# A change to a kernel

A Trainium2 kernel in raw Bass. Each change is traced through the code before it is run; then its result is given, and at the end why.

## The inputs

From the reference program:

~~~python
D_MODEL = 1024
BATCH = 1
SEQ = 1024
DEPTH = 1
DEC_BATCH = 8
DEC_SEQ = 4
PAST_LEN = 8192
PAGE_SIZE = 128
SSM_D_INNER = 1536
SSM_HEAD_DIM = 64
SSM_HEADS = SSM_D_INNER // SSM_HEAD_DIM
SSM_GROUPS = 4
SSM_HEADS_PER_GROUP = SSM_HEADS // SSM_GROUPS
SSM_STATE = 128
SSM_CONV = 4
SSM_CHUNK = 128
SSM_CONV_DIM = SSM_D_INNER + 2 * SSM_GROUPS * SSM_STATE
GM_WIDTH = 512
GM_GROUPS = 4
GM_GROUP_DIM = GM_WIDTH // GM_GROUPS
GM_CHUNK = 128
IN_DIM = SSM_D_INNER + SSM_CONV_DIM + SSM_HEADS + 2 * GM_WIDTH
MEM_LEN = 256
MEM_HEADS = 4
MEM_HEAD_DIM = D_MODEL // MEM_HEADS
MOE_GROUPS = 4
MOE_EXPERTS_PER_GROUP = 4
MOE_EXPERTS = MOE_GROUPS * MOE_EXPERTS_PER_GROUP
MOE_TOP_K = 2
MOE_D_FF = 512
MOE_BLOCK = 128
NORM_EPS = 1e-6
kernel_name = 'hybrid_ssd_gmlp_hmoe_decode_step'
~~~

The reference program's inputs, by name, type and shape:

~~~text
x_prompt: float32 [1, 1024, 1024]
x_sample: float32 [8, 4, 1024]
mem_prompt: float32 [1, 256, 1024]
state_ssm: float32 [1, 8, 24, 64, 128]
state_conv: float32 [1, 8, 3, 2560]
cache_mem_k: float32 [1, 8, 256, 4, 256]
cache_mem_v: float32 [1, 8, 256, 4, 256]
norm_mix: float32 [1, 1024]
w_in: float32 [1, 1024, 5144]
conv_w: float32 [1, 4, 2560]
conv_b: float32 [1, 2560]
dt_bias: float32 [1, 24]
a_log: float32 [1, 24]
d_skip: float32 [1, 24]
ssm_norm: float32 [1, 1536]
w_a_proj: float32 [1, 1536, 1024]
gm_ln_g: float32 [1, 512]
gm_ln_b: float32 [1, 512]
gm_ws: float32 [1, 4, 128, 128]
gm_bs: float32 [1, 4, 128]
w_b_proj: float32 [1, 512, 1024]
w_gate: float32 [1, 1024, 2048]
b_gate: float32 [1, 2048]
w_out: float32 [1, 1024, 1024]
norm_mem: float32 [1, 1024]
norm_memkv: float32 [1, 1024]
w_mem_q: float32 [1, 1024, 1024]
w_mem_k: float32 [1, 1024, 1024]
w_mem_v: float32 [1, 1024, 1024]
w_mem_o: float32 [1, 1024, 1024]
norm_ffn: float32 [1, 1024]
w_router_group: float32 [1, 1024, 4]
b_router_group: float32 [1, 4]
w_router_expert: float32 [1, 1024, 16]
b_router_expert: float32 [1, 4, 4]
w_expert_gate: float32 [1, 16, 1024, 512]
w_expert_up: float32 [1, 16, 1024, 512]
w_expert_down: float32 [1, 16, 512, 1024]
norm_final: float32 [1024]
~~~

## The kernel

This version passes the check below. Parts that the changes do not touch are left out, as marked.

~~~python
from contextlib import ExitStack
import numpy as np
import concourse.bass as bass
import concourse.mybir as mybir
from concourse.alu_op_type import AluOpType as ALU
ACT = mybir.ActivationFunctionType
AX = mybir.AxisListType.X
F32 = mybir.dt.float32
I32 = mybir.dt.int32
U32 = mybir.dt.uint32
F32R = mybir.dt.float32r
P = 128
# ... lines 13 to 15 left out
NB, LS = 8, 4
NS = NB * LS
T = SEQ + NS
# ... lines 19 to 22 left out
H, HD, G, R, N = 24, 64, 4, 6, 128
DI = H * HD
GW = R * HD
CONV = 4
CD = DI + 2 * G * N
CF = CD // P
XF = DI // P
GM = 512
GMF = GM // P
ML, MH, MD = 256, 4, 256
# ... lines 33 to 47 left out
    def __init__(self, eng, sem, base=0):
        self.eng, self.sem, self.base, self.n = eng, sem, base, 0
# ... lines 50 to 53 left out
def mid(ap, n):
    return ap.unsqueeze(1).to_broadcast([ap.shape[0], n, ap.shape[1]])
def last(ap, n):
    return ap.unsqueeze(2).to_broadcast([ap.shape[0], ap.shape[1], n])
# ... lines 58 to 75 left out
    def sem(self, name):
        s = self.nc.alloc_semaphore(name)
        self.sems.append(s)
        return s
# ... lines 80 to 86 left out
def stage_constants(g):
    nc, d = g.nc, g.d
    ps = g.psum
    with ExitStack() as ctx:
# ... lines 91 to 119 left out
        def _(pool):
# ... lines 121 to 124 left out
            nc.gpsimd.memset(g.rowmask[:], 1.0).then_inc(s_one, 1)
# ... lines 126 to 133 left out
            sel(g.colmask[:], g.colmask[:], [[-LS, NB], [1, NS]], ALU.is_ge, 0.0, 0, 0).then_inc(s_msk, 1)
            sel(g.rowmask[:], g.rowmask[:], [[-LS, NB]], ALU.is_ge, 0.0, 0, 1).then_inc(s_msk, 1)
# ... lines 136 to 142 left out
        def _(pe):
# ... lines 144 to 146 left out
            nc.tensor.transpose(ps[:, 1, 0:VEC_B], vb[:], g.ident[0:VEC_B, 0:VEC_B]).then_inc(s_tr, 1)
            for f in range(CF):
                tr = nc.tensor.transpose(ps[:, 2, f * 3 * NB:(f + 1) * 3 * NB], sc[:, f * P:(f + 1) * P],
                                         g.ident[0:3 * NB, 0:3 * NB])
            tr.then_inc(s_tr2, 1)
# ... lines 152 to 156 left out
        def _(dve):
# ... lines 158 to 163 left out
            nc.vector.tensor_copy(g.cst[:].rearrange("p f r -> p (f r)"), ps[:, 2, 0:CF * 3 * NB]).then_inc(s_ev, 1)
def stage_norm(g, tag, x, gain, dst, tiles, x_dram=None, rows_dram=None):
    nc, ps = g.nc, g.psum
    RING = 3
    assert tiles % RING == 0 or tiles < RING
    ring = min(RING, tiles)
    with ExitStack() as ctx:
# ... lines 171 to 203 left out
        def _(pool):
# ... lines 205 to 207 left out
            nc.gpsimd.tensor_scalar(ms[:], ss[:], 1.0 / D, EPS, ALU.mult, ALU.add).then_inc(s_ms, 1)
# ... lines 209 to 217 left out
        def _(act):
# ... lines 219 to 226 left out
            for t in range(tiles):
# ... lines 228 to 232 left out
                nc.scalar.activation(xn[:, q, :], x[:, t, :], ACT.Copy, scale=rstd[:, t:t + 1]).then_inc(s_xn, 1)
        @block.tensor
        def _(pe):
            for t in range(tiles):
# ... lines 237 to 240 left out
                for k in range(DK):
                    tr = nc.tensor.transpose(ps[:, 2 * q + k // 4, (k % 4) * P:(k % 4 + 1) * P],
                                             xn[:, q, k * P:(k + 1) * P], g.ident[:])
                tr.then_inc(s_tr, 1)
# ... lines 245 to 267 left out
def stage_rows(g):
    nc, ps, hT = g.nc, g.psum, g.R2T
# ... lines 270 to 272 left out
    with ExitStack() as ctx:
# ... lines 274 to 327 left out
        def _(pe):
            for j in range(NZ + 1):
                for c in range(NT):
# ... lines 331 to 343 left out
                    if n == NT:
                        pe.wait_ge(s_dte, 2)
                        for t in range(NT):
                            tr = nc.tensor.transpose(ps[:, 6, t * H:(t + 1) * H], dtT[:, t * P:(t + 1) * P],
                                                     g.ident[0:H, 0:H])
                        tr.then_inc(s_dt, 1)
# ... lines 350 to 366 left out
        def _(act):
            def softplus():
# ... lines 369 to 371 left out
                nc.scalar.activation(t1[:], t1[:], ACT.Exp, scale=-1.0).then_inc(s_act, 1)
# ... lines 373 to 380 left out
            def w_high(j):
                act.wait_ge(s_w[j % 2], 16 * (j // 2 + 1))
                for p in range(PW):
# ... lines 384 to 387 left out
                    nc.scalar.activation(piece(wh, p), raw(j, p), ACT.Copy).then_inc(s_wh, 1)
            def high(c):
                nc.scalar.activation(tile(hh, c), tile(hT, c), ACT.Copy).then_inc(s_hh, 1)
# ... lines 391 to 394 left out
            nc.scalar.activation(wdth[:], wdt[:], ACT.Copy).then_inc(s_dh, 1)
# ... lines 396 to 419 left out
        def _(dve):
# ... lines 421 to 424 left out
            def low(c):
                dve.wait_ge(s_hh, c + 1)
                nc.vector.tensor_tensor(tile(hl, c), tile(hT, c), tile(hh, c).bitcast(F32), ALU.subtract).then_inc(s_hl, 1)
# ... lines 428 to 468 left out
            for c in range(NT):
# ... lines 470 to 472 left out
                nc.vector.tensor_tensor(g.v[:, c, :], g.v[:, c, :], g.lnb[:], ALU.add).then_inc(s_vo, 1)
        @block.gpsimd
        def _(pool):
            pool.wait_ge(s_vm, NT)
            nc.gpsimd.tensor_scalar(rs[:], mv[:, :, 1], 1.0, EPS, ALU.mult, ALU.add).then_inc(s_vm, 1)
# ... lines 478 to 495 left out
def stage_turned(g):
    nc, ps = g.nc, g.psum
# ... lines 498 to 502 left out
    with ExitStack() as ctx:
# ... lines 504 to 516 left out
        s_st = g.sem("t_state_in")
# ... lines 518 to 545 left out
        def _(pe):
# ... lines 547 to 556 left out
            pe.wait_ge(s_ls, CF + 2)
            for r in range(3):
                if r:
                    pe.wait_ge(s_le, r)
                for k in range(8 if r < 2 else 4):
                    f = 8 * r + k
                    tr = nc.tensor.transpose(ps[0:27, 6 + k // 4, (k % 4) * P:(k % 4 + 1) * P],
                                             g.lasts[:, f, :], g.ident[:])
                tr.then_inc(s_lt, 1)
        @block.scalar
        def _(act):
            act.sem_inc(s_pf, 2)
            def high(f, n, q):
                act.wait_ge(s_w[q], n * 16)
                nc.scalar.activation(wh[:, q], w[:, q], ACT.Copy).then_inc(s_wh, 1)
# ... lines 572 to 594 left out
            for f in range(GMF):
                act.wait_ge(s_mm, CF + f + 1)
# ... lines 597 to 612 left out
            act.wait_ge(s_co, CF + 2)
            act.wait_ge(s_ls, CF + 2)
# ... lines 615 to 619 left out
            for q in range(2):
                act.wait_ge(s_sto[q], 16 * (CF // 2))
                act.wait_ge(s_gst[q], 16 * (GF // 2))
        @block.vector
        def _(dve):
            nc.vector.memset(cb[:, :, 0:CONV - 1], 0.0).then_inc(s_z, 1)
            dve.sem_inc(s_co, 2)
            dve.sem_inc(s_wl, 2)
# ... lines 628 to 632 left out
            with dve.Fori(0, CF // 2) as i:
                for q in range(2):
# ... lines 635 to 637 left out
                    dve.wait_ge(s_st, f + 1)
# ... lines 639 to 658 left out
        def _(pool):
            pool.sem_inc(s_ls, 2)
            with pool.Fori(0, CF // 2) as i:
                for q in range(2):
                    f = i * 2 + q
                    pool.wait_ge(s_co, f + 1)
                    nc.gpsimd.tensor_copy(sample_view(cb[:, q, :], 0, CONV - 1),
                                          g.cst[:, f, :].rearrange("p (b j) -> p b j", j=CONV - 1)).then_inc(s_st, 1)
# ... lines 667 to 670 left out
def stage_gmlp(g):
    nc, ps, d = g.nc, g.psum, g.d
    with ExitStack() as ctx:
# ... lines 674 to 699 left out
        def _(pe):
            pe.wait_ge(s_w, 16)
            for gg in range(G):
                tr = nc.tensor.transpose(ps[:, 0, gg * P:(gg + 1) * P], wr[:, gg, :], g.ident[:])
            tr.then_inc(s_tr, 1)
# ... lines 705 to 718 left out
        def _(dve):
# ... lines 720 to 723 left out
            nc.vector.tensor_tensor(ws[:], ws[:], mid(g.btri[:], G), ALU.mult).then_inc(s_wT, 1)
            for c in range(NT):
# ... lines 726 to 729 left out
                if c < NC:
                    nc.vector.tensor_tensor(s, src, g.bs[:], ALU.add).then_inc(s_sb, 1)
# ... lines 732 to 740 left out
def stage_ssd(g):
    nc, ps = g.nc, g.psum
    XW = R * HD
    TX, YO, RB, YD, ST, YT = 0, 1, 3, 5, 6, 7
    gain = VEC["ssm_norm"]
    STEPS = NC * G
    with ExitStack() as ctx:
# ... lines 748 to 753 left out
        xdd = g.sb("s_xdd", [P, 2, XW], ctx=ctx)
# ... lines 755 to 759 left out
        yn = g.sb("s_yn", [P, 2, XW], ctx=ctx)
        junk = g.sb("s_junk", [P, XW], ctx=ctx)
        h = g.sb("s_h", [P, G, XW], ctx=ctx)
# ... lines 763 to 766 left out
        s_tx, s_yo, s_rb, s_yd, s_st, s_yt = (g.sem("s_" + x) for x in (
# ... lines 768 to 772 left out
        s_xdd, s_hd, s_y3, s_yz, s_ms, s_rs, s_dtc = (g.sem("s_" + x) for x in (
            "xdd", "h_decayed", "y3", "yz", "mean", "rstd", "dta_chunk"))
        s_rl = g.sem("s_differences")
        s_ht, s_ho = g.sem("s_h_turned"), g.sem("s_h_rows_ready")
        block = ctx.enter_context(nc.Block("ssd"))
        def before(c, gg, k, first, do):
            if gg >= k:
                do(c, gg - k)
            elif not first:
                do(c - 1, gg - k + G)
# ... lines 783 to 786 left out
        def chunks(eng, body):
            body(0, True, False)
            with eng.Fori(1, NC - 1) as c:
# ... lines 790 to 792 left out
        def _(sp):
            def load(c, gg):
                x = g.x_scr[c].rearrange("p f t -> p f t")
                sp.dma_start(xin[:, gg, 0:3, :], x[:, 3 * gg:3 * gg + 3, :]).then_inc(s_in[gg], 16)
                sp.dma_start(xin[:, gg, 3:5, :], x[:, XF + gg:CF:G, :]).then_inc(s_in[gg], 16)
            def load_z(c, gg):
                sp.dma_start(zin[:, gg, :], g.z_scr[c][:, gg * XW:(gg + 1) * XW]).then_inc(s_zin[gg], 16)
# ... lines 800 to 802 left out
            with sp.Fori(1, NC) as c:
                for gg in range(G):
                    sp.wait_ge(s_yo, (c - 1) * 4 + gg + 1)
# ... lines 806 to 808 left out
            sp.wait_ge(s_ho, 1)
# ... lines 810 to 812 left out
        def _(pe):
            pe.wait_ge(s_dtc, 1)
            def front(c, gg):
# ... lines 816 to 819 left out
                for j in range(4):
                    tr = nc.tensor.transpose(ps[:, TX, j * P:(j + 1) * P], xb[:, j, :], g.ident[:])
                tr.then_inc(s_tx, 1)
                pe.wait_ge(s_y1, n + 1)
                pe.wait_ge(s_h, n + 1)
                nc.tensor.matmul(ps[:, YO + q, XW:XW + P], xb[:, 3, :], xb[:, 4, :], start=True, stop=True)
                nc.tensor.matmul(ps[:, YO + q, 0:XW], xb[:, 4, :], h[:, gg, :], start=True, stop=True).then_inc(s_yo, 1)
# ... lines 827 to 833 left out
            def turn(c, gg):
                n, q = c * 4 + gg, gg % 2
                pe.wait_ge(s_yn, n + G + 1)
                pe.wait_ge(s_ye, n)
                for j in range(3):
                    tr = nc.tensor.transpose(ps[:, YT, j * P:(j + 1) * P], yn[:, q, j * P:(j + 1) * P], g.ident[:])
                tr.then_inc(s_yt, 1)
            def back(c, gg):
                n, q = c * 4 + gg, gg % 2
                pe.wait_ge(s_att, n + 1)
                pe.wait_ge(s_y2, n)
                for r in range(R):
                    mm = nc.tensor.matmul(ps[:, YD, r * HD:(r + 1) * HD], att[:, q, r, :],
                                          xdt[:, q, r * HD:(r + 1) * HD], start=True, stop=True)
                mm.then_inc(s_yd, 1)
                pe.wait_ge(s_xdd, n + 1)
                pe.wait_ge(s_h, n + G)
                nc.tensor.matmul(ps[:, ST, 0:XW], xrb[:, q, XW:XW + P], xdd[:, q, :], start=True,
# ... lines 852 to 863 stand in the diff
                after(4, m, turn)
            pe.wait_ge(s_h, STEPS + G)
            pe.wait_ge(s_ye, STEPS)
            for j in range(XF):
                tr = nc.tensor.transpose(ps[:, j // 4, (j % 4) * P:(j % 4 + 1) * P],
                                         h[:, j // 3, (j % 3) * P:(j % 3 + 1) * P], g.ident[:])
            tr.then_inc(s_ht, 1)
        @block.scalar
        def _(act):
            act.sem_inc(s_st, 2)
            act.sem_inc(s_yd, 2)
            act.sem_inc(s_yn, G)
            def rows(c, gg):
                n, q = c * 4 + gg, gg % 2
                act.wait_ge(s_tx, n + 1)
                act.wait_ge(s_st, n + 1)
                nc.scalar.copy(xrb[:, q, :], ps[:, TX, :]).then_inc(s_xr, 1)
                act.wait_ge(s_rb, n + 1)
                act.wait_ge(s_yd, n + 1)
                for r in range(R):
                    e = nc.scalar.activation(att[:, q, r, :], ps[:, RB + r // 3, (r % 3) * P:(r % 3 + 1) * P],
                                             ACT.Relu, bias=g.acs[:, c, gg * R + r:gg * R + r + 1], scale=-1.0)
                e.then_inc(s_rl, 1)
                act.wait_ge(s_rl, n + 1)
                nc.scalar.activation(att[:, q], att[:, q], ACT.Exp, scale=-1.0).then_inc(s_e, 1)
            def squares(c, gg):
# ... lines 890 to 893 left out
                nc.scalar.activation(junk[:], yz[:, gg, :], ACT.Square, scale=XW ** -0.5,
                                     accum_out=ss[:, gg:gg + 1]).then_inc(s_ss, 1)
            def scale(c, gg):
# ... lines 897 to 900 left out
                nc.scalar.activation(yn[:, q, :], yz[:, gg, :], ACT.Copy, scale=rs[:, gg:gg + 1]).then_inc(s_yn, 1)
            def write(c, gg):
                n = c * 4 + gg
                act.wait_ge(s_yt, n + 1)
                for j in range(3):
                    f = 3 * gg + j
                    a = nc.scalar.activation(g.yT[:, f, bass.ds(c * P, P)], ps[:, YT, j * P:(j + 1) * P],
                                             ACT.Copy, scale=g.vecb[:, gain + f:gain + f + 1])
                a.then_inc(s_ye, 1)
            def body(c, first, last):
                for gg in range(G):
                    rows(c, gg)
                    before(c, gg, 3, first, scale)
                    before(c, gg, 2, first, squares)
                    before(c, gg, 4, first, write)
            chunks(act, body)
            for m in range(4):
                after(3, m, scale)
                after(2, m, squares)
                after(4, m, write)
            act.wait_ge(s_ht, 1)
            nc.scalar.copy(ho.rearrange("p f n -> p (f n)"),
                           ps[:, 0:3, :].rearrange("p b t -> p (b t)")).then_inc(s_ho, 1)
        @block.vector
        def _(dve):
            nc.vector.memset(h[:], 0.0).then_inc(s_h, G)
            dve.sem_inc(s_y1, 2)
            def hd(ap):
                return ap.rearrange("p (r d) -> p r d", d=HD)
            def front(c, gg):
                n, q = c * 4 + gg, gg % 2
                dve.wait_ge(s_yo, n + 1)
                nc.vector.tensor_tensor(cbm[:, q, :], ps[:, YO + q, XW:XW + P], g.tri[:], ALU.mult).then_inc(s_cbm, 1)
                if not (isinstance(c, int) and c == 0 and gg < 2):
                    dve.wait_ge(s_yz, n - 1)
                nc.vector.tensor_tensor(hd(y[:, q, :]), hd(ps[:, YO + q, 0:XW]),
                                        last(g.eacs[:, c, gg * R:(gg + 1) * R], HD), ALU.mult).then_inc(s_y1, 1)
                dve.wait_ge(s_xr, n + 1)
                dve.wait_ge(s_yd, n + 1)
                nc.vector.tensor_tensor(hd(xdt[:, q, :]), hd(xrb[:, q, 0:XW]),
                                        last(g.dt[:, c, gg * R:(gg + 1) * R], HD), ALU.mult)
                nc.vector.tensor_tensor(hd(xsk[:, q, :]), hd(xrb[:, q, 0:XW]),
                                        last(g.dskip[:, gg * R:(gg + 1) * R], HD), ALU.mult)
                dve.wait_ge(s_e, n + 1)
                dve.wait_ge(s_cbm, n + 1)
                nc.vector.tensor_tensor(att[:, q], att[:, q], mid(cbm[:, q, :], R), ALU.mult).then_inc(s_att, 1)
            def back(c, gg):
# ... lines 948 to 950 left out
                nc.vector.tensor_tensor(y[:, q, :], y[:, q, :], ps[:, YD, 0:XW], ALU.add).then_inc(s_y2, 1)
                dve.wait_ge(s_st, n + 3)
                dve.wait_ge(s_hd, n + 1)
                nc.vector.tensor_tensor(h[:, gg, :], h[:, gg, :], ps[:, ST, 0:XW], ALU.add).then_inc(s_h, 1)
            def body(c, first, last):
                for gg in range(G):
# ... lines 957 to 959 left out
                    elif not first:
# ... lines 961 to 964 left out
        def _(pool):
# ... lines 966 to 969 left out
            def front(c, gg):
                n, q = c * 4 + gg, gg % 2
                pool.wait_ge(s_xr, n + 1)
                pool.wait_ge(s_st, n + 1)
                nc.gpsimd.tensor_tensor(hd(xdd[:, q, :]), hd(xrb[:, q, 0:XW]),
                                        last(g.dte[:, c, gg * R:(gg + 1) * R], HD), ALU.mult).then_inc(s_xdd, 1)
                pool.wait_ge(s_yo, n + 1)
                pool.wait_ge(s_h, n + 1)
                nc.gpsimd.tensor_tensor(hd(h[:, gg, :]), hd(h[:, gg, :]),
                                        last(g.etot[:, c, gg * R:(gg + 1) * R], HD), ALU.mult).then_inc(s_hd, 1)
            def gated(c, gg):
# ... lines 981 to 983 left out
                nc.gpsimd.tensor_tensor(yz[:, gg, :], y[:, q, :], xsk[:, q, :], ALU.add).then_inc(s_y3, 1)
# ... lines 985 to 987 left out
            def rstd(c, gg):
                n = c * 4 + gg
                pool.wait_ge(s_ss, n + 1)
                nc.gpsimd.tensor_tensor(ss[:, gg:gg + 1], ss[:, gg:gg + 1], g.eps[:, 0:1], ALU.add).then_inc(s_ms, 1)
                pool.wait_ge(s_ms, n + 1)
                nc.gpsimd.tensor_tensor(rs[:, gg:gg + 1], ss[:, gg:gg + 1], g.mhalf[:, 0:1], ALU.pow).then_inc(s_rs, 1)
            def body(c, first, last):
                for gg in range(G):
                    if gg == 0 and not first:
# ... lines 997 to 999 left out
                    before(c, gg, 3, first, rstd)
                    before(c, gg, 1, first, gated)
                    if gg == 2 and not last:
                        pool.wait_ge(s_rb, c * 4 + 2)
                        keep_dta(c + 1, 0)
            keep_dta(0, 0)
            keep_dta(0, 1)
            chunks(pool, body)
            for m in range(3):
                after(3, m, rstd)
                after(1, m, gated)
def stage_ssd_sample(g):
    nc, ps, c = g.nc, g.psum, NC
    XW = R * HD
    gain = VEC["ssm_norm"]
    h_in = g.d["state_ssm"][0].rearrange("b h p n -> b (h p) n")
    with ExitStack() as ctx:
        xr = g.sb("q_rows", [NS, CD - G * N], ctx=ctx)
        xdt = g.sb("q_xdt", [NS, DI], ctx=ctx)
        xdd = g.sb("q_xdd", [NS, DI], ctx=ctx)
        xsk = g.sb("q_xskip", [NS, DI], ctx=ctx)
# ... lines 1021 to 1028 stand in the diff
        et = g.sb("q_etot", [P, XF, NB], ctx=ctx)
        y = g.sb("q_y", [NS, DI], ctx=ctx)
# ... lines 1031 to 1037 stand in the diff
        s_v = g.sem("q_vector")
        s_g = g.sem("q_pool")
        s_ht = g.sem("q_h_turned")
        s_hc = g.sem("q_hT_ready")
        s_dx = g.sem("q_dta_spread")
        s_cm = g.sem("q_c_masked_ready")
        s_yo = g.sem("q_yoff")
        s_ys = g.sem("q_yoff_added")
        s_hd = g.sem("q_h_decayed_ready")
        s_st = g.sem("q_state_product")
        s_hn = g.sem("q_h_new")
        s_yd, s_yz, s_ms, s_yn, s_tail = (g.sem("q_" + x) for x in (
            "ydiag", "y_gated", "mean", "y_normed", "y_chain"))
# ... lines 1051 to 1072 stand in the diff
        def _(pe):
            for f in range(XF + G):
                nc.tensor.transpose(ps[0:NS, f // 4, (f % 4) * P:(f % 4 + 1) * P], g.xbs[:, f, :], g.ident[:])
            for gg in range(G):
                nc.tensor.matmul(ps[0:NS, 4, gg * NS:(gg + 1) * NS], g.xbs[:, XF + gg, :], g.xbs[:, XF + G + gg, :],
                                 start=True, stop=True)
            for h in range(H):
                at = h * NS
                nc.tensor.matmul(ps[0:NS, 5 + at // BANK, at % BANK:at % BANK + NS],
                                 g.dta[0:NS, c, h:h + 1].to_broadcast([NS, NS]), g.btri[:], start=True, stop=True)
            for j in range(XF):
                if j == 0:
                    pe.wait_ge(s_dx, 1)
                mm = nc.tensor.matmul(ps[:, 7, j * NB:(j + 1) * NB], y[:, j * P:(j + 1) * P], g.rowmask[:],
                                      start=True, stop=True)
            mm.then_inc(s_p, 1)
            pe.wait_ge(s_v, 5)
            pe.wait_ge(s_g, 1)
            for h in range(H):
                at = h * HD
                mm = nc.tensor.matmul(ps[0:NS, at // BANK, at % BANK:at % BANK + HD], att[:, h, :],
# ... lines 1094 to 1120 stand in the diff
        @block.scalar
        def _(act):
            act.wait_ge(s_p, 1)
            nc.scalar.copy(xr[:], ps[0:NS, 0:4, :].rearrange("p b t -> p (b t)")).then_inc(s_a, 1)
# ... lines 1125 to 1138 stand in the diff
                                         accum_out=ss[:, gg:gg + 1])
            a.then_inc(s_a, 1)
            act.wait_ge(s_p, 3)
            for f in range(XF):
                nc.scalar.activation(g.yT[:, f, SEQ:T], ps[:, 0, f * NS:(f + 1) * NS], ACT.Copy,
                                     scale=g.vecb[:, gain + f:gain + f + 1])
# ... lines 1145 to 1167 stand in the diff
        def _(dve):
            nc.vector.tensor_copy(y[:].rearrange("p (h d) -> p h d", d=HD),
                                  last(g.dta[0:NS, c, :], HD)).then_inc(s_dx, 1)
            dve.wait_ge(s_p, 1)
            for h0_, n_, b_ in ((0, 16, 5), (16, 8, 6)):
                op = nc.vector.tensor_tensor(att[:, h0_:h0_ + n_, :],
                                             ps[0:NS, b_, 0:n_ * NS].rearrange("p (h t) -> p h t", t=NS),
                                             last(g.acs[0:NS, c, h0_:h0_ + n_], NS), ALU.subtract)
            ch = Chain(dve, s_dx, 1)
            ch.done(op)
            ch = Chain(dve, s_v)
            ch.done(nc.vector.tensor_scalar(att[:], att[:], 0.0, None, ALU.min))
            ch.done(nc.vector.tensor_tensor(cbm[:], ps[0:NS, 4, 0:G * NS].rearrange("p (g t) -> p g t", t=NS),
                                            mid(g.btri[:], G), ALU.mult))
            dve.wait_ge(s_a, 3)
            for gg in range(G):
                a = att[:, gg * R:(gg + 1) * R, :]
                op = nc.vector.tensor_tensor(a, a, mid(cbm[:, gg, :], R), ALU.mult)
            ch.done(op)
            ch.done(nc.vector.tensor_tensor(xdt[:].rearrange("p (h d) -> p h d", d=HD),
# ... lines 1188 to 1205 stand in the diff
            y3 = y[:].rearrange("p (h d) -> p h d", d=HD)
            tc = Chain(dve, s_tail)
            tc.done(nc.vector.tensor_tensor(y3, y3, last(g.eacs[0:NS, c, :], HD), ALU.mult))
            tc.done(nc.vector.tensor_tensor(y[:], y[:], yd[:], ALU.add))
            tc.done(nc.vector.tensor_tensor(y[:], y[:], xsk[:], ALU.add))
            nc.vector.tensor_tensor(y[:], y[:], zin, ALU.mult).then_inc(s_yz, 1)
            dve.wait_ge(s_a, 4)
            nc.vector.tensor_scalar(ss[:], ss[:], 1.0 / XW, EPS, ALU.mult, ALU.add).then_inc(s_ms, 1)
            dve.wait_ge(s_g, 2)
            nc.vector.tensor_tensor(y[:].rearrange("p (g w) -> p g w", w=XW), y[:].rearrange("p (g w) -> p g w", w=XW),
                                    last(ss[:], XW), ALU.mult).then_inc(s_yn, 1)
def stage_merge(g):
    nc, ps, d = g.nc, g.psum, g.d
    yh, yl = g.y_parts
    uh, ul = g.u_parts
    KT = XF + GMF
    wa = d["w_a_proj"][0].rearrange("(k p) n -> p k n", p=P)
    wb = d["w_b_proj"][0].rearrange("(k p) n -> p k n", p=P)
    KS = (slice(0, XF), slice(XF, KT))
    with ExitStack() as ctx:
# ... lines 1226 to 1237 left out
        s_st = [g.sem(f"m_stored{i}") for i in range(2)]
# ... lines 1239 to 1242 left out
        def _(sp):
# ... lines 1244 to 1246 left out
            with sp.Fori(0, DK // 2) as i:
# ... lines 1248 to 1254 left out
            for s in range(2):
                sp.wait_ge(s_st[s], 16 * (DK // 2))
        @block.tensor
        def _(pe):
            def product(m, q, acts):
# ... lines 1260 to 1262 left out
                kt = GMF if q else XF
                for n in range(3):
                    x = slice(n * SLAB, (n + 1) * SLAB)
                    for k in range(kt):
                        if n == 0:
                            acts(k)
                        j = (XF if q else 0) + k
# ... lines 1270 to 1273 left out
            product(1, 1, lambda k: pe.wait_ge(s_sl, XF + k + 1))
            with pe.Fori(1, DK) as f:
# ... lines 1276 to 1278 left out
        def _(act):
            def w_high(f, q):
                act.wait_ge(s_w[q], f * 16 + 16)
                act.wait_ge(s_mm, f * 2 + q + 1)
                nc.scalar.activation(wh[:, KS[q]], w[:, KS[q]], ACT.Copy).then_inc(s_wh, 1)
            act.sem_inc(s_mm, 2)
            for q in range(2):
                w_high(0, q)
            for t in range(KT):
                src, dst = (g.yT[:, t], yh[:, t]) if t < XF else (g.uT[:, t - XF], uh[:, t - XF])
                nc.scalar.activation(dst, src, ACT.Copy).then_inc(s_sh, 1)
            def tile(i, s, more):
# ... lines 1291 to 1295 left out
                act.dma_start(g.merged_scr[f], mo[:, s, :]).then_inc(s_st[s], 16)
            with act.Fori(0, DK // 2 - 1) as i:
# ... lines 1298 to 1302 left out
        def _(dve):
# ... lines 1304 to 1312 left out
            dve.sem_inc(s_wl, 2)
            dve.sem_inc(s_pr, 2)
# ... lines 1315 to 1330 left out
        def _(pool):
            with pool.Fori(0, DK // 2) as i:
                for s in range(2):
                    f = i * 2 + s
                    pool.wait_ge(s_pr, f * 2 + 4)
                    pool.wait_ge(s_st[s], i * 16)
                    nc.gpsimd.tensor_tensor(mo[:, s, :], gt[:, 0, :], gt[:, 1, :], ALU.add).then_inc(s_ad, 1)
def stage_add_rows(g, tag, act_T, w_dram, x, x_dram=None, act_dram=None):
    nc, ps = g.nc, g.psum
    wv = w_dram.rearrange("(k p) n -> p k n", p=P)
    with ExitStack() as ctx:
# ... lines 1342 to 1344 left out
        s_a = g.sem(tag + "_act_loaded")
# ... lines 1346 to 1350 left out
        def _(sp):
            if act_dram is not None:
                sp.dma_start(act_T[:, :, 0:T], act_dram.rearrange("k p t -> p k t")).then_inc(s_a, 16)
# ... lines 1354 to 1366 left out
        def _(pe):
            if act_dram is not None:
                pe.wait_ge(s_a, 16)
# ... lines 1370 to 1381 left out
        def _(dve):
            if x_dram:
                dve.wait_ge(s_x, 16 * len(x_dram))
            for j in range(2):
                for c in range(NT):
# ... lines 1387 to 1389 left out
                    nc.vector.tensor_tensor(o, o, ps[:, n % 4, :], ALU.add).then_inc(s_ad, 1)
def stage_mem_kv(g, mT, kT, vr):
    nc, ps, d = g.nc, g.psum, g.d
    wk = d["w_mem_k"][0].rearrange("(k p) n -> p k n", p=P)
    wv = d["w_mem_v"][0].rearrange("(k p) n -> p k n", p=P)
    with ExitStack() as ctx:
# ... lines 1396 to 1413 left out
        def _(pe):
# ... lines 1415 to 1425 left out
            for k in range(DK):
                for t in range(MT):
                    tr = nc.tensor.transpose(ps[:, 4 + k // 2, (k % 2) * ML + t * P:(k % 2) * ML + (t + 1) * P],
                                             kr[:, t, k * P:(k + 1) * P], g.ident[:])
            tr.then_inc(s_tr, 1)
        @block.scalar
        def _(act):
            for j in range(4):
                for t in range(MT):
# ... lines 1435 to 1437 left out
                    nc.scalar.copy(dst, ps[:, n % 4, :]).then_inc(s_ev, 1)
# ... lines 1439 to 1443 left out
def stage_query(g, hT, qT):
    nc, ps = g.nc, g.psum
    wq = g.d["w_mem_q"][0].rearrange("(k p) n -> p k n", p=P)
    with ExitStack() as ctx:
# ... lines 1448 to 1459 left out
        def _(act):
            act.sem_inc(s_pf, 2)
# ... lines 1462 to 1466 left out
def stage_attention(g, qT, kT, vr, oT):
    nc, ps = g.nc, g.psum
    S, PT, O = 0, 2, 4
    with ExitStack() as ctx:
# ... lines 1471 to 1483 left out
        first = 2 * T // P
        @block.sync
        def _(sp):
            sp.wait_ge(s_zr, 1)
            sp.dma_start(g.moe_scr[first * P:NSLOT, :].rearrange("(b p) n -> p b n", p=P),
                         mid(zr[:], NBLK - first)).then_inc(s_zf, 16)
# ... lines 1490 to 1503 left out
        def _(pe):
            pe.sem_inc(s_s, MH)
# ... lines 1506 to 1513 left out
            def turn(c, h):
                n, q = c * 4 + h, h % 2
                pe.wait_ge(s_pn, n + 1)
                pe.wait_ge(s_pc, n + 1)
                for t in range(MT):
                    tr = nc.tensor.transpose(ps[:, PT + q, t * P:(t + 1) * P], pr[:, q, t * P:(t + 1) * P], g.ident[:])
                tr.then_inc(s_pt, 1)
# ... lines 1521 to 1545 left out
        def _(act):
            act.sem_inc(s_e, 2)
            act.sem_inc(s_oc, 2)
# ... lines 1549 to 1570 left out
        def _(dve):
            dve.sem_inc(s_pt, 2)
            dve.sem_inc(s_pc, 2)
# ... lines 1574 to 1601 left out
def stage_attention_sample(g, qT, oT):
    nc, ps, d = g.nc, g.psum, g.d
    k_in = d["cache_mem_k"][0].rearrange("b m h e -> b m (h e)")
    v_in = d["cache_mem_v"][0].rearrange("b m h e -> b m (h e)")
    KT, S, PT, O = 0, 4, 5, 6
    with ExitStack() as ctx:
# ... lines 1608 to 1633 left out
        def _(pe):
            with pe.Fori(0, NB // 2) as i:
                for s in range(2):
# ... lines 1637 to 1640 left out
                    for k in range(DK):
                        for t in range(MT):
                            at = (k % 2) * ML + t * P
                            tr = nc.tensor.transpose(ps[:, KT + k // 2, at:at + P], kr[:, s, t, k * P:(k + 1) * P],
                                                     g.ident[:])
                    tr.then_inc(s_tr, 1)
# ... lines 1647 to 1656 left out
                    for t in range(MT):
                        tr = nc.tensor.transpose(ps[:, PT, t * P:(t + 1) * P], pr[:, t * P:(t + 1) * P], g.ident[:])
                    tr.then_inc(s_pt, 1)
# ... lines 1660 to 1702 left out
    nc, ps, d = g.nc, g.psum, g.d
# ... lines 1704 to 1874 left out
def stage_experts(g, m):
    nc, ps, d = g.nc, g.psum, g.d
    X, GA, UP, HT, DN = 0, 2, 3, 4, 5
    out_v = g.moe_scr.rearrange("(b p) n -> b p n", p=P)
    with ExitStack() as ctx:
# ... lines 1880 to 1896 left out
        s_wh, s_wl, s_dh, s_dl, s_res, s_xt, s_xh, s_xl, s_g, s_u, s_sg, s_h, s_ht, s_hh, s_hl, s_dn, s_oc, s_o, s_of = (
# ... lines 1898 to 1908 left out
        def each_block(eng, plain, last_of):
            def expert(e, final):
                first, n = start(eng, e), more(eng, e)
# ... lines 1912 to 1942 left out
        def _(pool):
            pool.wait_ge(s_t, 16)
            def gather(b):
                pool.wait_ge(s_xt, b + 1)
                pool.sem_inc(s_go, 1)
                nc.gpsimd.tensor_copy(idx[:], tab[:, bass.ds(b, 1)]).then_inc(s_ix, 1)
                pool.wait_ge(s_ix, b + 1)
                pool.sem_inc(s_go, 1)
# ... lines 1951 to 1953 left out
            def finish(b):
                pool.wait_ge(s_oc, b + 1)
                pool.sem_inc(s_go, 1)
                nc.gpsimd.dma_start(out_v[b], ob[:]).then_inc(s_o, 16)
                pool.wait_ge(s_o, b * 16 + 16)
                pool.sem_inc(s_of, 1)
# ... lines 1960 to 1967 left out
            pool.sem_inc(s_go, 1)
        @block.tensor
        def _(pe):
            pe.sem_inc(s_xt, 1)
            def turn(b):
                pe.wait_ge(s_x, b * 16 + 16)
                pe.wait_ge(s_xl, b)
                for k in range(DK):
                    tr = nc.tensor.transpose(ps[:, X + k // 4, (k % 4) * P:(k % 4 + 1) * P],
                                             xb[:, k * P:(k + 1) * P], g.ident[:])
                tr.then_inc(s_xt, 1)
# ... lines 1979 to 2003 left out
            def turn_h(b):
                pe.wait_ge(s_h, b + 1)
                pe.wait_ge(s_hl, b)
                for k in range(FK):
                    tr = nc.tensor.transpose(ps[:, HT, k * P:(k + 1) * P], hh[:, k * P:(k + 1) * P], g.ident[:])
                tr.then_inc(s_ht, 1)
# ... lines 2010 to 2029 left out
        def _(act):
# ... lines 2031 to 2046 left out
            def h_high(b):
                act.wait_ge(s_ht, b + 1)
# ... lines 2049 to 2133 left out
def stage_final(g, x, m):
    nc = g.nc
    RING = 3
    with ExitStack() as ctx:
# ... lines 2138 to 2145 left out
        s_a, s_x, s_ss, s_ms, s_rs, s_y = (g.sem("f_" + x_) for x_ in (
# ... lines 2147 to 2186 left out
        def _(dve):
            def add(c):
# ... lines 2189 to 2211 left out
def build(nc, d, out, stages=99):
# ... lines 2213 to 2228 left out
    with g.ctx as top:
        g.psum = top.enter_context(nc.psum_tensor("psum", [P, 8, BANK], F32))
        g.ident = g.sb("ident", [P, P])
# ... lines 2232 to 2236 left out
        g.colmask = g.sb("colmask", [P, NB, NS])
        g.rowmask = g.sb("rowmask", [NS, NB])
# ... lines 2239 to 2243 left out
        g.big, big_at = g.sb_at("big", [P, 2 * NT * D])
# ... lines 2245 to 2268 left out
            g.xbs = g.sb("xbs", [P, CF, NS], ctx=mix)
# ... lines 2270 to 2364 left out
~~~

## The check

Each version is built for the chip and then run in the instruction-level simulator with its race detector on. The run must end, and the outputs must be finite and agree with the reference within bounds. A version can fail by a data race, a semaphore race, a deadlock, NaN or inf, wrong values, a read of memory that it has not written, or a refusal by the build. The simulator fills memory that was never written with NaN and refuses most reads of bytes that still belong to an earlier tile. The race detector takes semaphore waits and drains, with what follows from them, as order. Queue order serves between TensorE's matmuls and transposes, except in the row-tile case below; on another engine it does not order a compute instruction's write after an earlier compute instruction's read, whatever the distance. It also counts as data races, when nothing orders them, two engines on one PSUM bank and 32-partition quadrant, reads included; two matmuls from different row tiles of one tiling mode into one bank and quadrant; and two Pool instructions in which different Q7 cores both read or both write the same 16 partitions, the cores being counted from each operand's start partition. A wait on an engine's compute instruction covers its earlier compute instructions. Most reads of SBUF or PSUM bytes last written under another tensor's name are refused, padding included.

## Change 1, to the kernel above

~~~diff
--- before.py
+++ after.py
@@ -852,12 +852,12 @@
                                  stop=True).then_inc(s_st, 1)
             def body(c, first, last):
                 for gg in range(G):
+                    before(c, gg, 4, first, turn)
                     if gg < G - 1:
                         front(c, gg + 1)
                     elif not last:
                         front(c + 1, 0)
                     back(c, gg)
-                    before(c, gg, 4, first, turn)
             front(0, 0)
             chunks(pe, body)
             for m in range(4):
@@ -1021,8 +1021,12 @@
         zin = xr[:, 0:DI]
         bm = g.big[0:NS, 0:NB * G * N].rearrange("p (b n) -> p b n", b=NB)
         H0 = NB * G * N
-        h0 = g.big[:, H0:H0 + 2 * DI].rearrange("p (s f n) -> p s f n", s=2, n=N)
-        hT = g.big[:, H0 + 2 * DI:H0 + 3 * DI]
+        RING = 4
+        h0 = g.big[:, H0:H0 + RING * DI].rearrange("p (s f n) -> p s f n", s=RING, n=N)
+        hnew = g.big[:, H0 + RING * DI:H0 + (RING + 2) * DI].rearrange("p (s f n) -> p s f n", s=2, n=N)
+        hT = g.big[:, H0 + (RING + 2) * DI:H0 + (RING + 3) * DI].rearrange("p (f w) -> p f w", f=2)
+        HF, HG = XF // 2, G // 2
+        TB, YO, ST = (0, 2), 4, 6
         cm = g.sb("q_c_masked", [P, 2, G, NS], ctx=ctx)
         cbm = g.sb("q_cb", [NS, G, NS], ctx=ctx)
         att = g.sb("q_att", [NS, H, NS], ctx=ctx)
@@ -1031,7 +1035,8 @@
         yd = g.sb("q_ydiag", [NS, DI], ctx=ctx)
         ss = g.sb("q_ss", [NS, G], ctx=ctx)
         s_z = g.sem("q_z_loaded")
-        s_h0 = [g.sem(f"q_h0_loaded{i}") for i in range(2)]
+        s_bm = g.sem("q_b_masked")
+        s_h0 = [g.sem(f"q_h0_loaded{i}") for i in range(RING)]
         s_ho = [g.sem(f"q_h_stored{i}") for i in range(2)]
         s_p = g.sem("q_products")
         s_a = g.sem("q_act")
@@ -1051,22 +1056,17 @@
         block = ctx.enter_context(nc.Block("ssd_sample"))
         @block.sync
         def _(sp):
-            for s in range(2):
-                sp.dma_start(h0[:, s], h_in[s].rearrange("(j p) n -> p j n", p=P)).then_inc(s_h0[s], 16)
+            for n in range(RING):
+                sp.dma_start(h0[:, n], h_in[n].rearrange("(j p) n -> p j n", p=P)).then_inc(s_h0[n], 16)
             sp.wait_ge(s_v, 5)
             sp.wait_ge(s_g, 1)
             sp.dma_start(zin, g.z_scr[c][0:NS, :]).then_inc(s_z, 16)
-            def store(n, s):
-                sp.wait_ge(s_hn, n + 1)
-                sp.dma_start(g.out["ssm_s"][n].rearrange("(j p) n -> p j n", p=P), h0[:, s]).then_inc(s_ho[s], 16)
-            with sp.Fori(0, NB // 2 - 1) as i:
-                for s in range(2):
-                    store(i * 2 + s, s)
-                for s in range(2):
-                    sp.wait_ge(s_ho[s], i * 16 + 16)
-                    sp.dma_start(h0[:, s], h_in[i * 2 + s + 2].rearrange("(j p) n -> p j n", p=P)).then_inc(s_h0[s], 16)
-            for s in range(2):
-                store(NB - 2 + s, s)
+            for n in range(NB):
+                sp.wait_ge(s_hn, n * 2 + 2)
+                sp.dma_start(g.out["ssm_s"][n].rearrange("(j p) n -> p j n", p=P), hnew[:, n % 2]).then_inc(s_ho[n % 2], 16)
+                if n + RING < NB:
+                    sp.dma_start(h0[:, n % RING], h_in[n + RING].rearrange("(j p) n -> p j n", p=P)
+                                 ).then_inc(s_h0[n % RING], 16)
             for s in range(2):
                 sp.wait_ge(s_ho[s], 16 * (NB // 2))
         @block.tensor
@@ -1094,27 +1094,38 @@
                                       xdt[:, at:at + HD], start=True, stop=True)
             mm.then_inc(s_p, 1)
             pe.wait_ge(s_yd, 1)
-            with pe.Fori(0, NB // 2) as i:
-                for s in range(2):
-                    n = i * 2 + s
-                    pe.wait_ge(s_h0[s], i * 16 + 16)
-                    pe.wait_ge(s_hn, n)
-                    for j in range(XF):
-                        tr = nc.tensor.transpose(ps[:, j // 4, (j % 4) * P:(j % 4 + 1) * P], h0[:, s, j, :], g.ident[:])
-                    tr.then_inc(s_ht, 1)
-                    pe.wait_ge(s_hc, n + 1)
+            def turn(n, f):
+                if f == 0:
+                    pe.wait_ge(s_h0[n % RING], 16 * (n // RING + 1))
+                pe.wait_ge(s_hc, 2 * n + f + 1)
+                for j in range(HF):
+                    tr = nc.tensor.transpose(ps[:, TB[f] + j // 4, (j % 4) * P:(j % 4 + 1) * P],
+                                             h0[:, n % RING, f * HF + j, :], g.ident[:])
+                tr.then_inc(s_ht, 1)
+            def products(n, f):
+                m = 2 * n + f
+                pe.wait_ge(s_hc, m + 3)
+                if f == 0:
                     pe.wait_ge(s_cm, n + 1)
-                    pe.wait_ge(s_ys, n)
-                    for gg in range(G):
-                        mm = nc.tensor.matmul(ps[0:NS, 3 + gg, 0:XW], cm[:, s, gg, :], hT[:, gg * XW:(gg + 1) * XW],
-                                              start=True, stop=True)
-                    mm.then_inc(s_yo, 1)
-                    for j in range(XF):
-                        mm = nc.tensor.matmul(ps[:, j // 4, (j % 4) * P:(j % 4 + 1) * P], xdd[:, j * P:(j + 1) * P],
-                                              bm[:, n, (j // 3) * N:(j // 3 + 1) * N], start=True, stop=True)
-                    mm.then_inc(s_st, 1)
+                pe.wait_ge(s_ys, m)
+                for k in range(HG):
+                    mm = nc.tensor.matmul(ps[0:NS, YO + k, 0:XW], cm[:, n % 2, f * HG + k, :],
+                                          hT[:, f, k * XW:(k + 1) * XW], start=True, stop=True)
+                mm.then_inc(s_yo, 1)
+                pe.wait_ge(s_hn, m)
+                for j in range(HF):
+                    t = f * HF + j
+                    mm = nc.tensor.matmul(ps[:, ST + j // 4, (j % 4) * P:(j % 4 + 1) * P], xdd[:, t * P:(t + 1) * P],
+                                          bm[:, n, (t // 3) * N:(t // 3 + 1) * N], start=True, stop=True)
+                mm.then_inc(s_st, 1)
+            pe.wait_ge(s_bm, 1)
+            turn(0, 0)
+            for m in range(2 * NB):
+                if m + 1 < 2 * NB:
+                    turn((m + 1) // 2, (m + 1) % 2)
+                products(m // 2, m % 2)
             pe.wait_ge(s_yn, 1)
-            pe.wait_ge(s_hn, NB)
+            pe.wait_ge(s_hn, 2 * NB)
             for f in range(XF):
                 tr = nc.tensor.transpose(ps[:, 0, f * NS:(f + 1) * NS], y[:, f * P:(f + 1) * P], g.ident[0:NS, 0:NS])
             tr.then_inc(s_p, 1)
@@ -1125,14 +1136,20 @@
             nc.scalar.activation(et[:].rearrange("p j b -> p (j b)"), ps[:, 7, 0:XF * NB], ACT.Exp).then_inc(s_a, 1)
             act.wait_ge(s_v, 1)
             nc.scalar.activation(att[:], att[:], ACT.Exp).then_inc(s_a, 1)
+            for b in range(NB):
+                a = nc.scalar.activation(bm[:, b, :], xr[:, DI:DI + G * N], ACT.Copy, scale=g.rowmask[:, b:b + 1])
+            a.then_inc(s_bm, 1)
             act.wait_ge(s_p, 2)
             nc.scalar.copy(yd[:], ps[0:NS, 0:3, :].rearrange("p b t -> p (b t)")).then_inc(s_yd, 1)
-            with act.Fori(0, NB // 2) as i:
-                for s in range(2):
-                    n = i * 2 + s
-                    act.wait_ge(s_ht, n + 1)
-                    act.wait_ge(s_yo, n)
-                    nc.scalar.copy(hT, ps[:, 0:3, :].rearrange("p b t -> p (b t)")).then_inc(s_hc, 1)
+            act.sem_inc(s_hc, 2)
+            act.sem_inc(s_yo, 2)
+            with act.Fori(0, NB) as n:
+                for f in range(2):
+                    m = n * 2 + f
+                    act.wait_ge(s_ht, m + 1)
+                    act.wait_ge(s_yo, m + 1)
+                    nc.scalar.copy(hT[:, f, :], ps[:, TB[f]:TB[f] + 2, :].rearrange("p b t -> p (b t)")[:, 0:HF * P]
+                                   ).then_inc(s_hc, 1)
             act.wait_ge(s_yz, 1)
             for gg in range(G):
                 a = nc.scalar.activation(xdt[:, gg * XW:(gg + 1) * XW], y[:, gg * XW:(gg + 1) * XW], ACT.Square,
@@ -1145,23 +1162,21 @@
         @block.gpsimd
         def _(pool):
             pool.wait_ge(s_a, 1)
-            for b in range(NB):
-                nc.gpsimd.tensor_scalar(bm[:, b, :], xr[:, DI:DI + G * N], g.rowmask[:, b:b + 1], None, ALU.mult)
             x3 = xr[:, 0:DI].rearrange("p (h d) -> p h d", d=HD)
             nc.gpsimd.tensor_tensor(xdd[:].rearrange("p (h d) -> p h d", d=HD), x3,
                                     last(g.dte[0:NS, c, :], HD), ALU.mult)
             nc.gpsimd.tensor_tensor(xsk[:].rearrange("p (h d) -> p h d", d=HD), x3,
                                     last(g.dskip[0:NS, :], HD), ALU.mult).then_inc(s_g, 1)
             pool.wait_ge(s_a, 2)
-            with pool.Fori(0, NB // 2) as i:
-                for s in range(2):
-                    n = i * 2 + s
-                    pool.wait_ge(s_yo, i * 2)
-                    nc.gpsimd.tensor_tensor(cm[:, s], g.xbs[:, XF + G:CF, :], mid(g.colmask[:, n, :], G),
-                                            ALU.mult).then_inc(s_cm, 1)
-                    pool.wait_ge(s_h0[s], i * 16 + 16)
-                    pool.wait_ge(s_ht, n + 1)
-                    nc.gpsimd.tensor_tensor(h0[:, s], h0[:, s], last(et[:, :, n], N), ALU.mult).then_inc(s_hd, 1)
+            for n in range(NB):
+                pool.wait_ge(s_yo, n * 2)
+                nc.gpsimd.tensor_tensor(cm[:, n % 2], g.xbs[:, XF + G:CF, :], mid(g.colmask[:, n, :], G),
+                                        ALU.mult).then_inc(s_cm, 1)
+                pool.wait_ge(s_h0[n % RING], 16 * (n // RING + 1))
+                for f in range(2):
+                    pool.wait_ge(s_ht, n * 2 + f + 1)
+                    o = h0[:, n % RING, f * HF:(f + 1) * HF]
+                    nc.gpsimd.tensor_tensor(o, o, last(et[:, f * HF:(f + 1) * HF, n], N), ALU.mult).then_inc(s_hd, 1)
             pool.wait_ge(s_ms, 1)
             nc.gpsimd.tensor_tensor(ss[:], ss[:], g.mhalf[0:NS, 0:G], ALU.pow).then_inc(s_g, 1)
         @block.vector
@@ -1188,18 +1203,22 @@
                                             xr[:, 0:DI].rearrange("p (h d) -> p h d", d=HD),
                                             last(g.dt[0:NS, c, :], HD), ALU.mult))
             ch.done(nc.vector.memset(y[:], 0.0))
-            with dve.Fori(0, NB // 2) as i:
-                for s in range(2):
-                    n = i * 2 + s
-                    dve.wait_ge(s_yo, n + 1)
-                    dve.wait_ge(s_ys, n)
-                    yv = y[:].rearrange("p (g w) -> p g w", w=XW)
-                    nc.vector.tensor_tensor(yv, yv, ps[0:NS, 3:7, 0:XW], ALU.add).then_inc(s_ys, 1)
-                    dve.wait_ge(s_st, n + 1)
-                    dve.wait_ge(s_hd, n + 1)
-                    nc.vector.tensor_tensor(h0[:, s].rearrange("p j n -> p (j n)"), h0[:, s].rearrange("p j n -> p (j n)"),
-                                            ps[:, 0:3, :].rearrange("p b t -> p (b t)"), ALU.add).then_inc(s_hn, 1)
-            dve.wait_ge(s_ys, NB)
+            for n in range(NB):
+                for f in range(2):
+                    m = n * 2 + f
+                    dve.wait_ge(s_yo, m + 3)
+                    dve.wait_ge(s_ys, m)
+                    yv = y[:, f * HG * XW:(f + 1) * HG * XW].rearrange("p (g w) -> p g w", w=XW)
+                    nc.vector.tensor_tensor(yv, yv, ps[0:NS, YO:YO + HG, 0:XW], ALU.add).then_inc(s_ys, 1)
+                    dve.wait_ge(s_st, m + 1)
+                    dve.wait_ge(s_hd, m + 1)
+                    if f == 0 and n >= 2:
+                        dve.wait_ge(s_ho[n % 2], 16 * (n // 2))
+                    nc.vector.tensor_tensor(hnew[:, n % 2, f * HF:(f + 1) * HF].rearrange("p j n -> p (j n)"),
+                                            h0[:, n % RING, f * HF:(f + 1) * HF].rearrange("p j n -> p (j n)"),
+                                            ps[:, ST:ST + 2, :].rearrange("p b t -> p (b t)")[:, 0:HF * P],
+                                            ALU.add).then_inc(s_hn, 1)
+            dve.wait_ge(s_ys, 2 * NB)
             dve.wait_ge(s_yd, 1)
             dve.wait_ge(s_g, 1)
             dve.wait_ge(s_z, 16)
~~~

### Trace

1. The diff, in order.
- `stage_ssd` PE body: `turn` moves ahead of `front` and `back`; touches bank YT=7, `yn`, `s_yn`, `s_ye`, `s_yt`.
- Layout: `h0` ring of 4, new `hnew` of 2, `hT` in two halves, all in `g.big`; banks TB 0/2, YO 4, ST 6.
- Semaphores: `s_bm` new, `s_h0` becomes four.
- SP: loads, stores and refills unrolled over `NB`=8.
- PE: `turn`/`products` over 16 half steps.
- ACT: builds `bm` from `xr`; pre-increments `s_hc` and `s_yo` by 2; copies halves.
- Pool: loses `bm`; `cm` and decay unrolled.
- DVE: half-width adds, new state goes to `hnew`.

2. Does the moved `turn` deadlock? At PE step m it is turn(m-4), waiting `s_yn >= (m-4)+G+1`, met by scale(m-4). ACT runs that in its step m-1, after rows(m-1). rows(m-1) needs front(m-1), and `s_yd >= m`, which with the initial 2 means back(m-3). Both were issued before step m. Pool's rstd(m-4) is in pool step m-1 and needs squares(m-4) from ACT step m-2. Nothing printed there needs front(m+1) or back(m). Bank 7: `pe.wait_ge(s_ye, n)` means write(n-1) finished reading it. The `xrb` and `att` reuse waits are on `s_st` and `s_yd`, not `s_yt`. The hunk closes on the printed lines; 827-833 and 997-999 are left out.

3. Extent in `g.big`. H0 = 8*4*128 = 4096; `h0` ends at 4096+6144 = 10240, `hnew` at 13312, `hT` at 14848. With T = 1056, nine row tiles and D = 1024, the tensor has 18432 columns, so the views are in bounds. Whether the columns past 8704 hold something live lies in lines left out.

4. PSUM reuse at the start. `turn(0,0)` writes banks 0 and 1 after `pe.wait_ge(s_yd, 1)`, which covers ACT's reads of 0-3 and 7. Banks 4, 5 and 6 were read by DVE before `s_v` reached 5, which PE also waited for. Closed.

5. Transposed halves. PE turn m waits `s_hc >= m+1`; less the initial 2, that is m-1 copies, so copy m-2 has left the same TB pair. At m=0 and 1 the initial 2 suffices. ACT copy m waits `s_ht >= m+1` and `s_yo >= m+1`, so products m-2 has finished with `hT[:, f]`. products m waits `s_hc >= m+3`, so copy m is done. The width 768 equals HF*P and HG*XW. At m=15 the wait is 18, and ACT reaches 2+16 = 18.

6. Can different increments meet one `s_yo` wait? Pool at n=1 waits 2, which ACT's `sem_inc(s_yo, 2)` alone supplies. PE's first increment follows `s_hc >= 3`, hence ACT's first copy, hence the earlier ACT increment. Pool at n=2 waits 4, two real products, so n=0 has released `cm[:,0]`. DVE waits `m+3`, which is m+1 real products. No mix is possible.

7. Output banks. YO is rewritten after `s_ys >= m`, ST after `s_hn >= m`; both mean DVE finished half m-1. ST takes six 128-column products, four in bank 6 and two in bank 7, and DVE reads 768 columns. They match.

8. State ring. Slot 0 for n=4 is refilled after `s_hn >= 2`; DVE's reads followed `s_hd`, which followed `s_ht`, so transpose, decay and add are all over. PE and Pool wait 32 on `s_h0[0]` for n=4. `hnew[:,0]` at n=2 waits `s_ho[0] >= 16`, the store of n=0. At n=7 the wait is 48 and SP ends at 64. turn(4,0), issued before products(7), needs only `s_hn` 2 for its refilled slot, long met. No cycle.

9. The new `bm` instructions. ACT order is: `nc.scalar.copy(xr[:], ...)` with `s_a` to 1, the `et` Exp with `s_a` to 2, `act.wait_ge(s_v, 1)`, the `att` Exp with `s_a` to 3, then `activation(bm[:, b, :], xr[:, DI:DI + G * N], ACT.Copy, scale=g.rowmask[:, b:b + 1])`. Operands are legal: SBUF, 32 partitions, a [32,1] scale. The read side is closed by `pe.wait_ge(s_bm, 1)`. The later `zin` DMA writes columns 0:DI only, disjoint from these reads.

10. What orders ACT's read of `xr` after ACT's own write? Previously Pool did the read, behind `pool.wait_ge(s_a, 1)`. ACT has no wait on `s_a`. Could `s_v >= 1` imply it? It comes from DVE's `ALU.min`, before which DVE waited only `s_p >= 1` and its own `s_dx`. PE reached `s_p` 1 after waiting `s_dx` alone. DVE's `s_a` wait comes later, before the `att` multiply. ACT's next wait, `s_p >= 2`, stands after the `bm` loop. So no printed chain leads from the `xr` copy's completion to the `bm` reads.

11. Do two instructions in between suffice? The Trainium skill's VectorE page says its DRAIN does not make a same-engine read-after-write safe; it measured one intervening DVE op removing the stale read, a timing observation for DVE. The PSUM page calls the ScalarE queue strict FIFO, which is issue order. The check counts waits and drains as order. This kernel also waits for its own results: `act.wait_ge(s_rl, n + 1)` on ACT, and `dve.wait_ge(s_cbm, n + 1)` even with three DVE instructions in between. The new read therefore stands as an unordered pair on `xr` columns 1536:2048. Whether the detector credits distance for a read after a write is the remaining doubt.

12. Weighing. The rings, banks, counts and moved `turn` close. What remains is the write of `xr` and its reads by `bm` on ACT with no completion wait, present on every schedule. The forecast is a data race there, with moderate confidence.

Verdict before the run: it fails with a data race (chance of passing: 36 in 100).

### Result

The version failed with a data race.

~~~text
RaceCondition: Single-core race (core 0)
READ(q_rows) without proper synchronization with prior op WRITE(q_rows) which is Activation instruction #756, but this READ is only synchronized with Activation instructions through #755.
Prior Instruction I-4678 : ACT TensorCopy wait:S[q_products]>=1 out=[dt.float32@q_rows_set:[[2048, 32], [1, 2048]]] in=[dt.float32@psum_set:[[4096, 32], [1, 2048]]]  update:S[q_act]++1
Current Instruction I-4682 : ACT Activation out=[dt.float32@big_set:[[18432, 32], [1, 512]]] in=[dt.float32@q_rows_set+1536:[[2048, 32], [1, 512]], 0, dt.float32@rowmask_set:[[8, 32], [1, 1]], 0] func=ActivationFunctionType.Copy 
~~~

## Trying a fix

Step 10 found this fault: I-4678 is the ACT copy into `xr` (`q_rows`) that raises `s_a` (`q_act`), instruction #756; I-4682 is the first `bm` activation, reading from column 1536, ordered only through #755. The repair tried supplies ACT's own completion wait before the `bm` loop.

~~~diff
--- before.py
+++ after.py
@@ -1137,4 +1137,5 @@
             act.wait_ge(s_v, 1)
             nc.scalar.activation(att[:], att[:], ACT.Exp).then_inc(s_a, 1)
+            act.wait_ge(s_a, 3)
             for b in range(NB):
                 a = nc.scalar.activation(bm[:, b, :], xr[:, DI:DI + G * N], ACT.Copy, scale=g.rowmask[:, b:b + 1])
~~~

Three ACT instructions ahead of the loop raise `s_a`, so 3 is reachable and covers the `xr` copy. The fourth increment follows `s_yz` later on ACT, after this wait, so no uncounted increment competes and no cycle arises. The remaining risk is a fault hidden behind this one: the views in `g.big` past column 8704, whose other users stand in left-out lines, or the moved `turn`. The printed counts close, so a pass is likelier. Chance of passing: 85 in 100.

The patched version passed the check.

The run confirms that the wait orders the `bm` reads after the `xr` copy, and that no other fault was hidden behind it in the simulator; the patched version was not run on a chip. The patch cures the fault. Value 3 also holds the loop for the two Exp activations, which `bm` does not need: value 1 already names the copy. The move of `bm` to ACT is kept.

## Why change 1 failed

The rule comes from the check: outside TensorE, where queue order serves except across row tiles, only waits and drains, with what follows from them, count as order, and a read after a write on ACT is no exception. In the passing kernel the same product stood on Pool, behind `pool.wait_ge(s_a, 1)`. Moving it to ACT left that wait behind on Pool.

Harm on a chip is unclear. The Trainium skill's VectorE page reports stale same-engine reads between consecutive ops, gone with one intervening DVE op; that is a measurement, not a guarantee for ScalarE.

The trace in hindsight. Step 10 decided it. Step 11's doubt, "Whether the detector credits distance for a read after a write", is settled for this pair: two activations in between earned no credit.

The patched version differs from the failing one by one wait, so the ring, `s_hc`, `s_yo`, `s_hn` and PSUM bank counts of steps 4 to 8 stand in the simulator. So do the moved `turn` of step 2 and the use of columns past 8704 in step 3, both of which depended partly on left-out lines. Step 10 also relied on `Chain`, whose body is not printed in full.

To carry over. When an instruction moves from one engine to the engine that produced its input, check that a wait or a drain, or what follows from one, still orders its read after the write. Outside TensorE, do not let queue position, or a wait on another engine that never waited for the producer, stand in for that order under this check.
